# A change to a kernel

A Trainium2 kernel in Tile for eight cores. Each change is traced through the code before it is run; then its result is given, and at the end why.

## The inputs

From the reference program:

~~~python
D_MODEL = 1024
BATCH = 1
SEQ = 256
DEPTH = 2
GLA_HEADS = 4
GLA_DK = 32
GLA_DV = 64
GLA_LOWRANK = 16
GLA_GATE_TAU = 16.0
MOBA_HEADS = 8
MOBA_HD = 64
MOBA_BLOCK = 256
MOBA_TOPK = 3
MOBA_QCHUNK = 128
ROT_DIM = MOBA_HD // 4
ROPE_THETA = 500000.0
HGRN_HEADS = 4
HGRN_DK = 64
HGRN_DV = 64
LIN_CHUNK = 16
GLA_KW = GLA_HEADS * GLA_DK
GLA_VW = GLA_HEADS * GLA_DV
MOBA_W = MOBA_HEADS * MOBA_HD
HGRN_KW = HGRN_HEADS * HGRN_DK
HGRN_VW = HGRN_HEADS * HGRN_DV
MIX_WIDTH = GLA_VW + MOBA_W + HGRN_VW
IN_SPLITS = (GLA_KW, GLA_KW, GLA_VW, GLA_VW, GLA_LOWRANK,
             MOBA_W, MOBA_W, MOBA_W,
             HGRN_KW, HGRN_KW, HGRN_VW, HGRN_VW)
IN_COLS = sum(IN_SPLITS)
MOE_GROUPS = 4
MOE_EXPERTS_PER_GROUP = 4
MOE_N_EXPERTS = MOE_GROUPS * MOE_EXPERTS_PER_GROUP
MOE_TOPK = 2
MOE_FF = 512
NORM_EPS = 1e-6
kernel_name = 'hymba_style_gla_moba_hgrn2_hmoe'
_drawn_inputs = setup_float32
def setup_float32(seed: int = 0) -> dict:
    key = jax.random.key(0)
    ks = jax.random.split(key, 17)
    f32 = jnp.float32
    nrm = lambda k, shape, s: jax.random.normal(k, shape, f32) * s
    gain = lambda k, shape: 1.0 + 0.02 * jax.random.normal(k, shape, f32)
    return {
        'x': nrm(ks[0], (BATCH, SEQ, D_MODEL), 1.0),
        'attn_norm_g': gain(ks[1], (DEPTH, D_MODEL)),
        'w_in': nrm(ks[2], (DEPTH, D_MODEL, IN_COLS), D_MODEL ** -0.5),
        'gla_gk_w2': nrm(ks[3], (DEPTH, GLA_LOWRANK, GLA_KW), GLA_LOWRANK ** -0.5),
        'gla_gk_b': nrm(ks[4], (DEPTH, GLA_KW), 0.1),
        'gla_norm_g': gain(ks[5], (DEPTH, GLA_DV)),
        'moba_qnorm_g': gain(ks[6], (DEPTH, MOBA_HD)),
        'moba_knorm_g': gain(ks[7], (DEPTH, MOBA_HD)),
        'hgrn_lb_param': nrm(ks[8], (DEPTH, HGRN_KW), 1.0),
        'hgrn_norm_g': gain(ks[9], (DEPTH, HGRN_DV)),
        'w_out': nrm(ks[10], (DEPTH, MIX_WIDTH, D_MODEL), MIX_WIDTH ** -0.5),
        'ffn_norm_g': gain(ks[11], (DEPTH, D_MODEL)),
        'w_router_group': nrm(ks[12], (DEPTH, D_MODEL, MOE_GROUPS), D_MODEL ** -0.5),
        'w_router_expert': nrm(ks[13], (DEPTH, D_MODEL, MOE_N_EXPERTS), D_MODEL ** -0.5),
        'w_exp_gate': nrm(ks[14], (DEPTH, MOE_N_EXPERTS, D_MODEL, MOE_FF), D_MODEL ** -0.5),
        'w_exp_up': nrm(ks[15], (DEPTH, MOE_N_EXPERTS, D_MODEL, MOE_FF), D_MODEL ** -0.5),
        'w_exp_down': nrm(ks[16], (DEPTH, MOE_N_EXPERTS, MOE_FF, D_MODEL), MOE_FF ** -0.5),
    }
def setup_float32(seed=0):
    import zlib
    import numpy as np
    out = dict(_drawn_inputs(seed))
    spreads = {}
    factors = {'moba_qnorm_g': 4.238, 'moba_knorm_g': 6.873}
    for name, (base, spread) in spreads.items():
        noise = np.random.default_rng([zlib.crc32(name.encode()), seed]).standard_normal(out[name].shape)
        drawn = base * np.exp(spread * noise) if base else spread * noise
        out[name] = __import__('jax').numpy.asarray(drawn.astype(out[name].dtype))
    for name, factor in factors.items():
        out[name] = (out[name] * factor).astype(out[name].dtype)
    return out
def setup_inputs():
    return {k: jnp.asarray(v).astype(jnp.bfloat16) for k, v in setup_float32(0).items()}
~~~

## The kernel

This version passes the check below. Parts that the changes do not touch are left out, as marked.

~~~python
import numpy as np
import ml_dtypes
from concourse import mybir
import concourse.bass as bass
F32 = mybir.dt.float32
BF = mybir.dt.bfloat16
HF = mybir.dt.float16
ACT = mybir.ActivationFunctionType
ALU = mybir.AluOpType
AX = mybir.AxisListType
EX = ("core_a", "core_b", "hbm")
GROUPS = [list(range(8))]
EPS = 1e-6
C = 64
FLOOR = -80.0
ZZ, QQ, KF, MQ, MK, MV, VV, GG = [64 * i for i in range(8)]
def input_shard_spec():
    return {
        "w_exp_gate": (None, EX, None, None),
        "w_exp_up": (None, EX, None, None),
        "w_exp_down": (None, EX, None, None),
        "w_out": (None, None, EX),
        "w_router_group": (None, EX, None),
        "w_router_expert": (None, EX, None),
        "ffn_norm_g": (None, EX),
    }
def _tables():
    s = np.arange(128)[:, None]
    t = np.arange(128)[None, :]
    dec = np.zeros((128, 9, 128), np.float32)
    msk = np.zeros((128, 8, 128), np.float32)
    for l in range(7):
        h = 1 << l
        base = t - t % (2 * h)
        mid = base + h
        right = t >= mid
        dec[:, l, :] = np.where(right, (s >= mid) & (s <= t), (s > t) & (s < mid))
        msk[:, l, :] = (s // (2 * h) == t // (2 * h)) & (s % (2 * h) < h) & (t % (2 * h) >= h)
    dec[:, 7, :] = s > t
    dec[:, 8, :] = s <= t
    msk[:, 7, :] = s == t
    p = np.arange(128)
    mcol = np.zeros((128, 356), np.float32)
    for i in range(32):
        for slot, lv in enumerate((0, 1, 2, 3, 4, 7)):
            mcol[:, slot * 32 + i] = msk[p, lv, 32 * (p // 32) + i]
    mcol[:, 224:256] = msk[:, 5, 32:64]
    mcol[:, 256:320] = msk[:, 6, 64:128]
    mcol[:, 320:352] = msk[:, 5, 96:128]
    mcol[p, 352 + p // 32] = 1.0
    ident = (s == t).astype(np.float32)
    upper = (s < t).astype(np.float32)
    neg = np.where(t <= s, 0.0, -1e30).astype(np.float32)
    ht = np.concatenate([ident, upper, np.broadcast_to(np.arange(C)[None], (128, C)), mcol, dec.reshape(128, -1)], axis=1).astype(np.float16)
    bt = np.concatenate([ident, neg], axis=1).astype(ml_dtypes.bfloat16)
    inv = 500000.0 ** (-(np.arange(0, 16, 2, dtype=np.float32) / 16.0))
    ang = np.arange(256, dtype=np.float32)[:, None] * inv[None, :].astype(np.float32)
    cs, sn = np.cos(ang), np.sin(ang)
    cc = np.concatenate([cs, cs], 1).reshape(2, 128, 16).transpose(1, 0, 2).reshape(128, 32)
    ss = np.concatenate([-sn, sn], 1).reshape(2, 128, 16).transpose(1, 0, 2).reshape(128, 32)
    ft = np.concatenate([cc, ss], axis=1).astype(np.float32)
    co = np.zeros((8, 8 + 64), np.float32)
    for c in range(8):
        g = c < 4
# ... lines 65 to 68 left out
        if g:
            co[c, 8:8 + 32] = 1.0
    return ht, bt, ft, co
def kernel(tc, ins, outs):
    nc = tc.nc
# ... lines 74 to 84 left out
    def bcast(ap):
        return ap.partition_broadcast(128).rearrange("q a d -> q (a d)")
    with tc.sbuf_pool(name="sb", bufs=1) as sb, tc.psum_pool(name="ps", bufs=7) as ps, tc.psum_pool(name="pw", bufs=1) as pw:
        scratch = pw.tile([128, 512], F32, name="scratch")
        def bank(name, shape, dt=F32):
            return ps.tile(shape, dt, name=name, tag="bank")
        main = [True]
        NL = (1, 1)
        late = []
        def after(dma, inst):
            tc.add_manual_dep(dma.ins, inst.ins.name, mybir.DependencyInfo(mybir.DependencyClass.Sync, mybir.DependencyReason.DATA), reason="load pacing")
        def order(inst, prev):
            if not main[0]:
                return
            tc.add_manual_dep(inst.ins, prev.ins.name, mybir.DependencyInfo(mybir.DependencyClass.NoSync, mybir.DependencyReason.SCHED_ONLY), reason="issue order")
        table = [nc.scalar.preload_act_table_set("natural_log_exp_and_others")]
        xd = ins["x"][0].rearrange("(t p) d -> p t d", p=128)
        x_tm = sb.tile([128, 2, 1024], BF, name="x_tm", tag="x_tm")
        bt = sb.tile([128, bt_np.shape[1]], BF, name="bt")
        g8 = sb.tile([8, 128], BF, name="g8")
        co = sb.tile([128, 72], F32, name="co")
        w2 = sb.tile([16, 2, 32], BF, name="w2")
        ht = sb.tile([128, ht_np.shape[1]], HF, name="ht")
        ft = sb.tile([128, ft_np.shape[1]], F32, name="ft")
        NH = 256 + C + 356
        idh = ht[:, 0:128]
        upp = ht[:, 128:256]
        iota = ht[:, 256:256 + C]
        mskm = ht[:, 256 + C:256 + C + 352]
        blk = ht[:, 256 + C + 352:NH]
        decm = ht[:, NH:NH + 9 * 128]
        idb = bt[:, 0:128]
        neg = bt[:, 128:256]
        idf_t = sb.tile([128, 128], F32, name="idf")
        idf = idf_t[:]
        cosT = ft[:, 0:32].rearrange("p (t f) -> p t f", t=2)
# ... lines 121 to 123 left out
        W = [sb.tile([128, 8, 512], BF, name=f"w{l}") for l in range(2)]
        WL = [sb.tile([128, 8, 16], BF, name=f"wl{l}") for l in range(2)]
        WO = [sb.tile([128, 8, 128], BF, name=f"wo{l}") for l in range(2)]
        Wg = [[sb.tile([128, 8, 512], BF, name=f"wg{l}{e}") for e in range(2)] for l in range(2)]
        Wu = [[sb.tile([128, 8, 512], BF, name=f"wu{l}{e}") for e in range(2)] for l in range(2)]
        Wd = [[sb.tile([128, 4, 1024], BF, name=f"wd{l}{e}") for e in range(2)] for l in range(2)]
# ... lines 130 to 135 left out
        nrm = sb.tile([128, 4, 2, 64], BF, name="nrm")
        def load_norm(eng, i, nm):
            return eng.dma_start(out=nrm[:, i, :, :].rearrange("p l d -> p (l d)"), in_=bcast(ins[nm].rearrange("(o l) d -> o (l d)", o=1)))
        load_norm(nc.scalar, 0, "moba_qnorm_g")
# ... lines 140 to 149 left out
        def load_attn(l, cols):
            wi = ins["w_in"][l].rearrange("(k p) n -> p k n", p=128)
            r = []
            for col in cols:
                if col is None:
                    r.append(nc.sync.dma_start(out=WL[l][:], in_=wi[:, :, 768:784]))
                else:
                    r.append(nc.sync.dma_start(out=W[l][:, :, col:col + 64], in_=wi[:, :, bass.ds(offs[col], 64)]))
            return r
        def load_out(l):
            wod = ins["w_out"][l]
            return [
                nc.sync.dma_start(out=WO[l][0:64, 0:4, :], in_=wod[0:256, :].rearrange("(r p) n -> p r n", p=64)),
                nc.sync.dma_start(out=WO[l][0:64, 4:8, :], in_=wod[768:1024, :].rearrange("(r p) n -> p r n", p=64)),
                nc.sync.dma_start(out=WO[l][64:128, :, :], in_=wod[256:768, :].rearrange("(r p) n -> p r n", p=64)),
            ]
        def load_expert(l, e, which):
            r = []
            for nm, t, kt in (("w_exp_gate", Wg, 8), ("w_exp_up", Wu, 8), ("w_exp_down", Wd, 4)):
                if nm[6] not in which:
                    continue
                src = ins[nm][l, e].rearrange("(k p) n -> p k n", p=128)
                for hf in range(2):
                    sl = slice(hf * kt // 2, (hf + 1) * kt // 2)
                    r.append(nc.sync.dma_start(out=t[l][e][:, sl, :], in_=src[:, sl, :]))
            return r
        def snap(k):
            offs[k] = nc.sync.snap(offs[k])
# ... lines 178 to 184 left out
        gb = sb.tile([128, 2, 32], BF, name="gb")
        lbp = sb.tile([128, 2, 64], BF, name="lbp")
# ... lines 187 to 189 left out
        for k in (MQ, MK, MV, VV, GG):
            snap(k)
            load_attn(0, (k,))
        gd.append(nc.gpsimd.dma_start(out=ht[:, 0:NH], in_=ht_d[:, 0:NH]))
        gd.append(nc.gpsimd.dma_start(out=ft[:], in_=ft_d[:, :]))
        gd.append(load_norm(nc.gpsimd, 2, "gla_norm_g"))
        gd.append(load_norm(nc.gpsimd, 3, "hgrn_norm_g"))
        for p, d in zip(gd, gd[1:]):
            order(d, p)
        nc.sync.dma_start(out=lbp[:], in_=ins["hgrn_lb_param"][:, bass.ds(nc.sync.snap(head * 64), 64)].partition_broadcast(128))
        xs = sb.tile([128, 2, 128], BF, name="xs")
        nc.vector.tensor_copy(xs[:], x_tm[:, :, bass.ds(vp * 128, 128)])
        load_out(0)
        rb = sb.tile([128, 2, 20], BF, name="rb")
        nc.sync.dma_start(out=rb[:, :, 0:4], in_=ins["w_router_group"].rearrange("l p n -> p l n"))
        nc.sync.dma_start(out=rb[:, :, 4:20], in_=ins["w_router_expert"].rearrange("l p n -> p l n"))
        gf = sb.tile([128, 2], BF, name="gf")
        for i in range(2):
            nc.sync.dma_start(out=gf[:, i:i + 1], in_=ins["ffn_norm_g"][i].unsqueeze(1))
        ga = sb.tile([128, 1], BF, name="ga")
        nc.sync.dma_start(out=ga[:], in_=ins["attn_norm_g"][1, bass.ds(pid * 128, 128)].unsqueeze(1))
        load_expert(0, 0, "gu")
        late.append(load_expert(0, 1, "gu")[2:] + load_expert(0, 0, "d") + load_expert(0, 1, "d"))
        ones_h = sb.tile([128, 256], HF, name="ones_h")
        nc.vector.memset(ones_h[:], 1.0)
        ones_b = sb.tile([128, 1], BF, name="ones_b")
        nc.vector.memset(ones_b[:], 1.0)
        def rsqrt(out, in_, scale):
            i = nc.scalar.activation(out, in_, ACT.Ln, bias=EPS, scale=scale)
            order(i, table[0])
            return nc.scalar.activation(out, out, ACT.Exp, scale=-0.5)
        def exchange(*parts):
            with tc.collective(replica_groups=GROUPS, shared_outs=[d for d, _, _ in parts], sems=len(parts)) as cc:
                incs = [cc.remote_dma_broadcast_einops(d, s, remote_sem=cc.sems[i], **kw) for i, (d, s, kw) in enumerate(parts)]
                for i, (d, s, kw) in enumerate(parts):
                    cc.wait_inc(cc.sems[i], incs[i], acquire=[d])
        def warm(n, prev, wait=None, eng=None):
            for _ in range(n if main[0] else 0):
                i = (eng or nc.tensor).matmul(scratch[:, 0:256], lhsT=ones_h[:, 0:128], rhs=ones_h[:], start=True, stop=True)
                if prev is not None:
                    order(i, prev)
                if wait is not None:
                    after(i, wait)
        def bc3(ap, t=2):
            return ap.unsqueeze(1).to_broadcast([128, t, ap.shape[-1]])
        def prepare(l):
            w = W[l]
            w2m = sb.tile([16, 64], BF, name=f"w2m{l}")
# ... lines 238 to 242 left out
            wlTs = sb.tile([16, 8, 128], BF, name=f"wlTs{l}", tag="wlTs")
# ... lines 244 to 248 left out
        class Queue:
            def __init__(self, eng):
                self.eng, self.prev = eng, None
            def __getattr__(self, op):
                def call(*a, **k):
                    i = getattr(self.eng, op)(*a, **k)
                    if self.prev is not None:
                        order(i, self.prev)
                    self.prev = i
                    return i
                return call
        consts = []
        class Held:
            def __init__(self, hold):
                self.hold = hold
            def __getattr__(self, op):
                def call(*a, **k):
                    i = getattr(nc.gpsimd, op)(*a, **k)
                    if self.hold is not None:
                        order(i, self.hold)
                    return i
                return call
        def constants(l, hold=None):
            pool = Held(hold)
            zqb = sb.tile([128, 128], F32, name=f"zqb{l}")
            (nc.vector if l == 0 else pool).memset(zqb[:], 0.0)
            (nc.vector if l == 0 else pool).tensor_scalar(zqb[:, 0:32], gb[:, l, :], isG, None, op0=ALU.mult)
            ch = sb.tile([128, 64], F32, name=f"ch{l}")
            if l == 0:
                pool.memset(ch[:], 1.0)
                pool.tensor_scalar(ch[:], ch[:], isH, None, op0=ALU.mult)
            qkg = sb.tile([128, 128], F32, name=f"qkg{l}")
            pool.tensor_scalar(qkg[:, 0:64], nrm[:, 0, l, :], 0.125, None, op0=ALU.mult)
            pool.tensor_copy(qkg[:, 64:128], nrm[:, 1, l, :])
            ln_g = sb.tile([128, 64], F32, name=f"ln_g{l}")
            lt = sb.tile([128, 64], F32, name=f"ln_t{l}")
            wr = sb.tile([128, 20], F32, name=f"wr{l}")
            gff = sb.tile([128, 1], F32, name=f"gff{l}")
            fills.append((lt, ln_g, wr, gff))
            return zqb, ch, qkg, ln_g, wr, gff
        fills = []
        def constants2(l, hold=None):
            lt, ln_g, wr, gff = fills[l]
            pool = Held(hold)
            pool.tensor_scalar(lt[:], nrm[:, 2, l, :], isG, None, op0=ALU.mult)
            pool.tensor_scalar(ln_g[:], nrm[:, 3, l, :], isH, None, op0=ALU.mult)
            pool.tensor_tensor(ln_g[:], ln_g[:], lt[:], op=ALU.add)
            pool.tensor_copy(wr[:], rb[:, l, :])
            pool.tensor_copy(gff[:], gf[:, l:l + 1])
        lb = sb.tile([128, 64], F32, name="lb")
        def lower_bound(hold, hold_act):
            ch = consts[1][1]
            i = nc.gpsimd.tensor_tensor(lb[:], lbp[:, 0, :], lbp[:, 1, :], op=ALU.subtract)
            order(i, hold)
            nc.gpsimd.tensor_scalar(lb[:], lb[:], 80.0, None, op0=ALU.min)
            order(nc.scalar.activation(lb[:], lb[:], ACT.Exp), hold_act)
            nc.scalar.activation(lb[:], lb[:], ACT.Ln, bias=1.0)
            i = nc.scalar.activation(lb[:], lb[:], ACT.Exp, scale=-1.0)
            nc.gpsimd.tensor_scalar(ch[:], lb[:], -1.0, 1.0, op0=ALU.mult, op1=ALU.add)
            nc.gpsimd.tensor_scalar(ch[:], ch[:], isH, None, op0=ALU.mult)
            nc.gpsimd.tensor_scalar(lb[:], lb[:], isH, None, op0=ALU.mult)
            return i
        ssq_in = sb.tile([128, 2], F32, name="ssq_in")
        xres0 = sb.tile([128, 256], F32, name="xres0")
        gaf = sb.tile([128, 1], F32, name="gaf")
        cmax = sb.tile([128, 2], F32, name="cmax")
        g0 = sb.tile([128, 8], F32, name="g0")
        w2f_t = sb.tile([16, 128], BF, name="w2f")
        w2f = w2f_t
        nc.vector.memset(w2f[:], 0.0)
        def network():
# ... lines 320 to 326 left out
            xT0 = sb.tile([128, 8, 256], HF, name=f"xT0{sfx}", tag="all4")
# ... lines 328 to 342 left out
            if main[0]:
                scr = sb.tile([128, 1024], BF, name="scr", tag="hs")
# ... lines 345 to 349 left out
            for l in range(2):
                def T(name, shape, dt=F32, tag=None):
                    return sb.tile(shape, dt, name=f"{name}_{l}{sfx}", tag=tag or name)
# ... lines 353 to 355 left out
                pe, dv, ac, pl = (Queue(q) for q in (nc.tensor, nc.vector, nc.scalar, nc.gpsimd))
                def project(o, w0, n, ts=(0, 1), last=True):
                    for t in ts:
                        for k in range(8):
                            pe.matmul(o[:, t, :], lhsT=xT[:, k, t * 128:(t + 1) * 128], rhs=W[l][:, k, w0:w0 + n], start=(k == 0), stop=(last and k == 7))
# ... lines 361 to 363 left out
                    def low_rank(t):
                        pu = bank(f"pu{t}{sfx}", [16, 128])
                        o = slice(t * 128, (t + 1) * 128)
                        for k in range(8):
                            pe.matmul(pu[:], lhsT=WL[0][:, k, :], rhs=xT[:, k, o], start=(k == 0), stop=(k == 7))
                        ac.copy(us[:, o], pu[:])
# ... lines 370 to 391 left out
                X = T("X", [128, 2, 128])
# ... lines 393 to 395 left out
                def head(t):
                    dv.scalar_tensor_tensor(X[:, t, :], pm[:, t, :], rstd[:, t:t + 1], qkg[:], op0=ALU.mult, op1=ALU.mult)
                def key(t):
                    dv.scalar_tensor_tensor(kfm[:, t, :], pk[:, t, :], rstd[:, t:t + 1], cmask, op0=ALU.mult, op1=ALU.mult)
# ... lines 400 to 418 left out
                kk = T("kk", [128, 2, 64])
                pl.tensor_tensor(kk[:], zc[:, :, 0:64], L1[:, :, 0:64], op=ALU.add)
                mss = T("mss", [128, 2, 2])
                msq = T("msq", [128, 2, 128])
# ... lines 423 to 425 left out
                rp = T("rp", [128, 2, 2, 16])
                rq = T("rq", [128, 2, 2, 16])
                pl.tensor_tensor(rp[:], X4[:, :, :, 0:16], cosT.unsqueeze(2).to_broadcast([128, 2, 2, 16]), op=ALU.mult)
                pl.tensor_tensor(rq[:, :, :, 0:8], X4[:, :, :, 8:16], sinT[:, :, 0:8].unsqueeze(2).to_broadcast([128, 2, 2, 8]), op=ALU.mult)
                pl.tensor_tensor(rq[:, :, :, 8:16], X4[:, :, :, 0:8], sinT[:, :, 8:16].unsqueeze(2).to_broadcast([128, 2, 2, 8]), op=ALU.mult)
                pl.tensor_tensor(X4[:, :, :, 0:16], rp[:], rq[:], op=ALU.add)
                if l == 0 and main[0]:
                    constants2(0, pl.prev)
                qk = T("qk", [128, 2, 2, 64], HF)
                dv.tensor_tensor(kk[:], kk[:], bc3(ch[:]), op=ALU.mult)
                dv.tensor_scalar(sq_[:], sq_[:], isH, qG, op0=ALU.mult, op1=ALU.add)
                dv.tensor_tensor(qk[:, :, 0, :], kk[:], kfm[:], op=ALU.add)
                dv.tensor_tensor(qk[:, :, 1, :], zq[:, :, 64:128], sq_[:], op=ALU.mult)
                dv.tensor_reduce(mss[:], msq[:].rearrange("p t (a b) -> p t a b", b=64), axis=AX.X, op=ALU.add)
                dps = [bank(f"dec{l}{sfx}0", [128, 512]), bank(f"dec{l}{sfx}1", [128, 384])]
                for c, (c0, c1) in enumerate(((0, 512), (512, 896))):
                    for t in range(2):
                        pe.matmul(dps[c][64 * t:64 * t + 64, :], lhsT=la[:, t, :], rhs=decm[:, c0:c1], start=True, stop=True)
                E = T("E", [128, 7, 128], HF)
                ac.activation(E[:, 0:4, :], dps[0][:].rearrange("p (l i) -> p l i", i=128), ACT.Exp, scale=tau)
                dpx = bank(f"decx{l}{sfx}", [64, 256])
                tp = bank(f"tp{l}{sfx}", [128, 3, 128], HF)
                for a in (0, 1):
                    for t in range(2):
                        pe.transpose(tp[64 * t:64 * t + 64, a, :], qk[:, t, a, :], idh)
                for t in range(2):
                    pe.matmul(dpx[:, t * 128:(t + 1) * 128], lhsT=la[:, t, :], rhs=decm[:, 896 + t * 128:1024 + t * 128], start=True, stop=True)
                pb = bank(f"pb{l}{sfx}", [128, 2, 192])
                project(pb, MV, 192)
                ac.activation(mss[:], mss[:], ACT.Ln, bias=EPS, scale=1.0 / 64)
                ac.activation(mss[:], mss[:], ACT.Exp, scale=-0.5)
                ac.activation(E[:, 4:7, :], dps[1][:].rearrange("p (l i) -> p l i", i=128), ACT.Exp, scale=tau)
                Ex = T("Ex", [64, 2, 128], HF)
                ac.activation(Ex[:], dpx[:].rearrange("p (l i) -> p l i", i=128), ACT.Exp, scale=tau[0:64, :])
                qkT = T("qkT", [128, 3, 128], HF)
                dv.tensor_copy(qkT[:, 0:2, :], tp[:, 0:2, :])
                pe.transpose(tp[0:64, 2, :], qk[:, 1, 1, :], idh)
                QS = T("QS", [128, 7, 128], HF)
                base = qkT[:, 0:2, :]
                for lv in (5, 6, 0, 1, 2, 3, 4):
                    h = 1 << lv
                    src = bass.AP(base.tensor, base.offset, [list(base.ap[0]), [128 + h, 2], [2 * h, 64 // h], [1, h]])
                    (pl if lv >= 5 else dv).tensor_copy(QS[:, lv, :].rearrange("p (b x h) -> p x b h", x=2, h=h), src)
                qkn = T("qkn", [128, 2, 128], HF)
                dv.tensor_tensor(qkn[:].rearrange("p t (a b) -> p t a b", b=64), X4, mss[:].unsqueeze(3).to_broadcast([128, 2, 2, 64]), op=ALU.mult)
                TL = T("TL", [128, 7, 128], HF)
                dv.tensor_tensor(TL[:, 0:4, :], E[:, 0:4, :], QS[:, 0:4, :], op=ALU.mult)
                dv.tensor_tensor(TL[:, 4:7, :], E[:, 4:7, :], QS[:, 4:7, :], op=ALU.mult)
                dv.tensor_copy(qkT[0:64, 2, :], tp[0:64, 2, :])
                R = T("R", [128, 2, 64])
                vb = T("vb", [128, 2, 128], HF)
                for t in range(2):
                    ac.activation(vb[:, t, :], pb[:, t, 0:128], ACT.Copy, scale=rstd[:, t:t + 1])
                mtp = bank(f"mtp{l}{sfx}", [64, 2, 256], HF)
                for t in range(2):
                    for a in range(2):
                        pe.transpose(mtp[:, a, t * 128:(t + 1) * 128], qkn[:, t, a * 64:(a + 1) * 64], idh)
                warm(2, None, eng=pe)
                mT = T("mT", [64, 2, 256], HF)
                ac.copy(mT[:], mtp[:])
                TX = T("TX", [64, 2, 128], HF)
                dv.tensor_tensor(TX[:, 0, :], Ex[:, 0, :], qkT[0:64, 0, :], op=ALU.mult)
                dv.tensor_tensor(TX[:, 1, :], Ex[:, 1, :], qkT[0:64, 2, :], op=ALU.mult)
                for t in range(2):
                    dv.tensor_scalar(R[:, t, :], pb[:, t, 128:192], rstd[:, t:t + 1], None, op0=ALU.mult)
                gs = T("gs", [128, 2, 64])
                pl.tensor_scalar(gs[:], R[:], FLOOR, None, op0=ALU.max)
                ac.activation(gs[:], gs[:], ACT.Exp, scale=-1.0)
                SM = [T(f"SM{t}", [128, 352], HF) for t in range(2)]
                SD = [T(f"SD{t}", [128, 32], HF) for t in range(2)]
                SF = [T(f"SF{t}", [128, 4, 32], HF) for t in range(2)]
                gg = T("gg", [128, 2, 64])
                SX = T("SXs", [128, 128], HF)
                mix = T("mix", [128, 2, 128], HF)
                pr = T("pr", [128, 384], HF)
                psm = T("psm", [128, 2])
                mxn = T("mxn", [128, 2])
                def linear_scores(t):
                    sp = bank(f"S{l}{sfx}{t}", [128, 352])
                    h = slice(64 * t, 64 * t + 64)
                    for lv in range(5):
                        for b in range(4):
                            o = slice(32 * b, 32 * b + 32)
                            pe.matmul(sp[o, 32 * lv:32 * lv + 32], lhsT=TL[h, lv, o], rhs=TL[h, lv, o], start=True, stop=True)
                    for b in range(4):
                        o = slice(32 * b, 32 * b + 32)
                        pe.matmul(sp[o, 160:192], lhsT=qkT[h, 0, o], rhs=qkT[h, 1, o], start=True, stop=True)
                    pe.matmul(sp[:, 192:256], lhsT=TL[h, 5, :], rhs=TL[h, 5, 0:64], start=True, stop=True)
                    pe.matmul(sp[:, 320:352], lhsT=TL[h, 5, :], rhs=TL[h, 5, 96:128], start=True, stop=True)
                    pe.matmul(sp[:, 256:320], lhsT=TL[h, 6, :], rhs=TL[h, 6, 64:128], start=True, stop=True)
                    dv.tensor_tensor(SM[t][:], sp[:], mskm, op=ALU.mult)
                def linear_combine(t, ex):
                    with nc.allow_low_precision("one nonzero term per sum"):
                        dv.tensor_reduce(SD[t][:], SM[t][:, 0:192].rearrange("p (l i) -> p i l", i=32), axis=AX.X, op=ALU.add)
                    ex.tensor_tensor(SF[t][:], SD[t][:].unsqueeze(1).to_broadcast([128, 4, 32]), blk.unsqueeze(2).to_broadcast([128, 4, 32]), op=ALU.mult)
                linear_scores(0)
                for t in range(2):
                    n = 128 * (t + 1)
                    sc = bank(f"sc{l}{sfx}{t}", [128, 256])
                    o = sc[:, 0:n]
                    pe.matmul(o, lhsT=mT[:, 0, t * 128:(t + 1) * 128], rhs=mT[:, 1, 0:n], start=True, stop=False)
                    pe.matmul(sc[:, n - 128:n], lhsT=idb, rhs=neg, start=False, stop=True)
                    if t == 1:
                        linear_combine(0, pl)
                    dv.tensor_reduce(mxn[:, t:t + 1], o, axis=AX.X, op=ALU.max, negate=True)
                    ac.activation(pr[:, 128 * t:128 * t + n], o, ACT.Exp, bias=mxn[:, t:t + 1], accum_out=psm[:, t:t + 1])
                    if t == 0:
                        ac.activation(gs[:], gs[:], ACT.Ln, bias=1.0)
                ac.activation(gs[:], gs[:], ACT.Exp, scale=-1.0)
                sxp = bank(f"SX{l}{sfx}", [128, 128])
                pe.matmul(sxp[:], lhsT=TX[:, 0, :], rhs=TX[:, 1, :], start=True, stop=True)
                ac.copy(SX[:], sxp[:])
                linear_scores(1)
                warm(3, None, eng=pe)
                linear_combine(1, dv)
                pl.tensor_tensor(gg[:], R[:], gs[:], op=ALU.mult)
                ggi = pl.tensor_tensor(gg[:], gg[:], bc3(ln_g[:]), op=ALU.mult)
                dv.reciprocal(psm[:], psm[:])
                oss = T("oss", [128, 2])
# ... lines 545 to 547 left out
                OB = []
                def linear_values(t):
                    op = bank(f"O{l}{sfx}{t}", [128, 64])
                    v = vb[:, t, 64:128]
                    if t == 1:
                        pe.matmul(op[:], lhsT=SX[:], rhs=vb[:, 0, 64:128], start=True, stop=False)
                    pe.matmul(op[:], lhsT=SF[t][:].rearrange("p b i -> p (b i)"), rhs=v, start=(t == 0), stop=False)
                    pe.matmul(op[96:128, :], lhsT=SM[t][:, 320:352], rhs=v, start=False, stop=False)
                    pe.matmul(op[:], lhsT=SM[t][:, 192:320], rhs=v, start=False, stop=True)
                    ac.activation(osc[:], op[:], ACT.Square, scale=0.125, accum_out=oss[:, t:t + 1])
                    OB.append(op)
                linear_values(0)
                for b in range(3):
                    pti = pe.transpose(pt[:, b, :], pr[:, b * 128:(b + 1) * 128], idh)
                dv.tensor_copy(pT[:], pt[:])
                linear_values(1)
                ob = bank(f"ob{l}{sfx}", [128, 2, 64])
                pe.matmul(ob[:, 0, :], lhsT=pT[:, 0, :], rhs=vb[:, 0, 0:64], start=True, stop=True)
                for b in range(2):
                    obi = pe.matmul(ob[:, 1, :], lhsT=pT[:, 1 + b, :], rhs=vb[:, b, 0:64], start=(b == 0), stop=(b == 1))
                mixf = lambda t: dv.scalar_tensor_tensor(mix[:, t, 0:64], OB[t][:], oss[:, t:t + 1], gg[:, t, :], op0=ALU.mult, op1=ALU.mult)
                ac.activation(oss[:], oss[:], ACT.Ln, bias=EPS)
# ... lines 570 to 573 left out
                mixf(1)
                warm(2, obi)
                mxp = bank(f"mxp{l}{sfx}", [128, 2, 128], HF)
                for t in range(2):
# ... lines 578 to 612 left out
                for t in range(2):
                    nc.tensor.matmul(e2f[:, t, :], lhsT=xg[:, t * 128:(t + 1) * 128], rhs=wr[:], start=True, stop=True)
                nc.vector.tensor_copy(pay2[:], e2f[:])
                for t in range(2):
                    nc.tensor.matmul(e2s[:, t:t + 1], lhsT=sq[:, t * 128:(t + 1) * 128], rhs=ones_b[:], start=True, stop=True)
                nc.vector.tensor_copy(pay2s[:], e2s[:])
                for t in range(2):
                    e2i = nc.tensor.transpose(e2t[:, t, :], xgh[:, t * 128:(t + 1) * 128], idh)
                nc.scalar.copy(pay2x[:], e2t[:])
                all2 = T("all2", [128, 8, 2, 128], HF)
                all2l = T("all2l", [128, 8, 2, 20])
                all2s = T("all2s", [128, 8, 2])
                exchange(
                    (all2l[:], pay2[:], dict(repeat="R p t f -> S p R t f")),
                    (all2s[:], pay2s[:], dict(repeat="R p t -> S p R t")),
                    (all2[:], pay2x[:], dict(repeat="R p t f -> S p R t f")),
                )
                warm(18, e2i)
                if l == 0:
                    x1g = T("x1g", [128, 256])
                    if main[0]:
                        nc.gpsimd.tensor_scalar(x1g[:], x1[:], gaf[:], None, op0=ALU.mult)
                dv = Queue(nc.vector)
                le = T("le", [128, 2, 4])
                st_i = dv.tensor_reduce(le[:], all2l[:, :, :, bass.ds(v_group * 4 + 4, 4)].rearrange("p r t f -> p t f r"), axis=AX.X, op=ALU.add)
                if main[0]:
                    for d in late[l][NL[l]:]:
                        after(d, st_i)
                stg = T("stg", [128, 2, 4])
# ... lines 642 to 664 left out
                dv.tensor_reduce(m1[:], le[:], axis=AX.X, op=ALU.max)
                dv.tensor_tensor(wt[:], mk[:], rs2[:].unsqueeze(2).to_broadcast([128, 2, 2]), op=ALU.mult)
                pps = bank(f"pos{l}{sfx}", [128, 2, 2])
                nc.tensor.matmul(pps[:, 0, :], lhsT=upp, rhs=mk[:, 0, :], start=True, stop=True)
                nc.tensor.matmul(pps[:, 1, :], lhsT=upp, rhs=mk[:, 1, :], start=True, stop=False)
                ppi = nc.tensor.matmul(pps[:, 1, :], lhsT=ones_h[:, 0:128], rhs=mk[:, 0, :], start=False, stop=True)
                warm(12, ppi)
                nblk = 1 if main[0] else 256 // C
                if nblk > 1:
                    posc = T("posc", [128, 2, 2])
                    nc.vector.tensor_copy(posc[:], pps[:])
                for b in range(nblk):
                    posb = pps
                    if nblk > 1:
                        pob = sb.tile([128, 2, 2], F32, name=f"pob{l}{sfx}{b}", tag="pob")
                        nc.vector.tensor_scalar(pob[:], posc[:], float(-C * b), None, op0=ALU.add)
                        posb = pob
                    def T(name, shape, dt=F32, tag=None):
                        return sb.tile(shape, dt, name=f"{name}_{l}{sfx}{b}", tag=tag or name)
                    PH = T("PH", [128, 2, 2, C], HF)
                    dv.tensor_tensor(PH[:], iota.unsqueeze(1).unsqueeze(1).to_broadcast([128, 2, 2, C]), posb[:].unsqueeze(3).to_broadcast([128, 2, 2, C]), op=ALU.is_equal)
                    PG = T("PG", [128, 2, 2, C], HF)
                    def place(out, weight):
                        dv.tensor_tensor(out[:], PH[:], weight[:].unsqueeze(3).to_broadcast([128, 2, 2, C]), op=ALU.mult)
                    place(PG, wt)
                    if b == 0:
                        dv.tensor_tensor(dd[:, :, 0:4], d4[:], rs2b, op=ALU.mult)
# ... lines 692 to 694 left out
                        ddx = nc.scalar.activation(dd[:], dd[:], ACT.Exp)
                    hs = T("hs", [128, 8, 128], HF)
                    for c in range(4):
                        hp = bank(f"hp{l}{sfx}{b}{c}", [128, 2, 128])
                        for i in range(2):
                            for t in range(2):
                                nc.tensor.matmul(hp[:, i, :], lhsT=all2[:, 2 * c + i, t, :], rhs=PG[:, t].rearrange("p e c -> p (e c)"), start=(t == 0), stop=(t == 1))
                        if c % 2 == 0:
                            hsi = nc.scalar.copy(hs[:, 2 * c:2 * c + 2, :], hp[:])
                        else:
                            dv.tensor_copy(hs[:, 2 * c:2 * c + 2, :], hp[:])
                    if b == 0:
                        if l == 0 and main[0]:
                            consts.append(constants(1, st_i))
                            constants2(1, st_i)
                            lbx = lower_bound(st_i, hsi)
                        if main[0]:
                            table[0] = nc.scalar.preload_act_table_set("silu_and_others")
                            order(table[0], ddx)
                            order(table[0], hsi)
                            if l == 0:
                                order(table[0], lbx)
                        dv.tensor_tensor(dd[:, :, 4:8], dd[:, :, 4:8], sel[:], op=ALU.mult)
                        sg = T("sg", [128, 2, 2])
                        dv.tensor_reduce(sg[:], dd[:].rearrange("p t (a b) -> p t a b", b=4), axis=AX.X, op=ALU.add)
                        den = T("den", [128, 2])
                        dv.scalar_tensor_tensor(den[:], sg[:, :, 1], 1e-30, sg[:, :, 0], op0=ALU.max, op1=ALU.mult)
                        dv.reciprocal(den[:], den[:])
                        own = T("own", [128, 2, 2], HF)
                        dv.tensor_tensor(own[:], dd[:, :, bass.ds(v_first + 4, 2)], den[:].unsqueeze(2).to_broadcast([128, 2, 2]), op=ALU.mult)
                    PC = T("PC", [128, 2, 2, C], HF)
                    place(PC, own)
                    pct = bank(f"pct{l}{sfx}{b}", [128, 2, 128], HF)
                    for t in range(2):
                        nc.tensor.transpose(pct[:, t, :], PC[:, t].rearrange("p e c -> p (e c)"), idh)
                    PCT = T("PCT", [128, 256], HF)
                    pcti = nc.vector.tensor_copy(PCT[:], pct[:].rearrange("p t d -> p (t d)"))
                    at = T("at", [128, 2, 4, C], HF)
                    sl_ = T("silu", [128, 2, 4, C])
                    for e, f0, nf in ((0, 0, 4), (1, 0, 2), (1, 2, 2)):
                        gp = bank(f"gp{l}{sfx}{b}{e}{f0}", [128, nf, C])
                        up = bank(f"up{l}{sfx}{b}{e}{f0}", [128, nf, C])
                        for dst, w in ((gp, Wg[l][e]), (up, Wu[l][e])):
                            for f in range(f0, f0 + nf):
                                for k in range(8):
                                    nc.tensor.matmul(dst[:, f - f0, :], lhsT=w[:, k, f * 128:(f + 1) * 128], rhs=hs[:, k, e * C:(e + 1) * C], start=(k == 0), stop=(k == 7))
                        sil = nc.scalar.activation(sl_[:, e, f0:f0 + nf], gp[:], ACT.Silu)
                        order(sil, table[0])
                        nc.vector.tensor_tensor(at[:, e, f0:f0 + nf], sl_[:, e, f0:f0 + nf], up[:], op=ALU.mult)
                    if l == 0 and main[0]:
                        table[0] = nc.scalar.preload_act_table_set("natural_log_exp_and_others")
                        order(table[0], sil)
                    ys = T("ys", [128, 8, 128], HF)
                    yps = [bank(f"yps{l}{sfx}{b}{dh}", [128, 4, 128]) for dh in range(2)]
                    for e in range(2):
                        for dh in range(2):
                            for f in range(4):
                                ydi = nc.tensor.matmul(yps[dh][e * C:(e + 1) * C].rearrange("p a b -> p (a b)"), lhsT=at[:, e, f, :], rhs=Wd[l][e][:, f, dh * 512:(dh + 1) * 512], start=(f == 0), stop=(f == 3))
                    ysi = nc.vector.tensor_copy(ys[:, 0:4, :], yps[0][:])
                    nc.scalar.copy(ys[:, 4:8, :], yps[1][:])
                    allP = T("allP", [128, 8, 256], HF, tag="all1")
                    all3 = T("all3", [128, 8, 128], HF)
                    exchange((allP[:], PCT[:], dict(repeat="R p f -> S p R f")), (all3[:], ys[:], dict(rearrange="R p S f -> S p R f")))
                    if b + 1 < nblk:
                        xap = bank(f"xap{l}{sfx}{b}", [128, 256])
                        for r in range(8):
                            nc.tensor.matmul(xap[:], lhsT=all3[:, r, :], rhs=allP[:, r, :], start=(r == 0), stop=(r == 7))
                        nc.vector.tensor_tensor(x1[:], x1[:], xap[:], op=ALU.add)
                if l == 0 and nblk > 1:
# ... lines 764 to 831 left out
        cm1 = sb.tile([128, 1], F32, name="cm1")
        nc.vector.tensor_tensor(cm1[:], cmax[:, 0:1], cmax[:, 1:2], op=ALU.max)
        cmi = sb.tile([128, 1], mybir.dt.int32, name="cmi")
# ... lines 835 to 840 left out
~~~

## The check

Each version is built for the chip and then run in the instruction-level simulator with its race detector on. The run must end, and the outputs must be finite and agree with the reference within bounds. A version can fail by a data race, a semaphore race, a deadlock, NaN or inf, wrong values, a read of memory that it has not written, or a refusal by the build. The simulator fills memory that was never written with NaN and refuses most reads of bytes that still belong to an earlier tile. Tile gives a tile its slot at its first write; tiles of one tag take their slots in the order in which the code first writes them, while other ready work may be reordered; a deadlock over slots is found when the kernel is built. The race detector takes semaphore waits and drains, with what follows from them, as order. Queue order serves between TensorE's matmuls and transposes, except in the row-tile case below; on another engine it does not order a compute instruction's write after an earlier compute instruction's read, whatever the distance. It also counts as data races, when nothing orders them, two engines on one PSUM bank and 32-partition quadrant, reads included; two matmuls from different row tiles of one tiling mode into one bank and quadrant; and two Pool instructions in which different Q7 cores both read or both write the same 16 partitions, the cores being counted from each operand's start partition. A wait on an engine's compute instruction covers its earlier compute instructions. Most reads of SBUF or PSUM bytes last written under another tensor's name are refused, padding included.

## Change 1, to the kernel above

~~~diff
--- before.py
+++ after.py
@@ -40,14 +40,14 @@
     dec[:, 8, :] = s <= t
     msk[:, 7, :] = s == t
     p = np.arange(128)
-    mcol = np.zeros((128, 356), np.float32)
+    mcol = np.zeros((128, 324), np.float32)
     for i in range(32):
         for slot, lv in enumerate((0, 1, 2, 3, 4, 7)):
             mcol[:, slot * 32 + i] = msk[p, lv, 32 * (p // 32) + i]
     mcol[:, 224:256] = msk[:, 5, 32:64]
-    mcol[:, 256:320] = msk[:, 6, 64:128]
-    mcol[:, 320:352] = msk[:, 5, 96:128]
-    mcol[p, 352 + p // 32] = 1.0
+    mcol[0:64, 256:320] = msk[0:64, 6, 64:128]
+    mcol[64:128, 256:320] = msk[64:128, 5, 64:128]
+    mcol[p, 320 + p // 32] = 1.0
     ident = (s == t).astype(np.float32)
     upper = (s < t).astype(np.float32)
     neg = np.where(t <= s, 0.0, -1e30).astype(np.float32)
@@ -89,7 +89,7 @@
         def bank(name, shape, dt=F32):
             return ps.tile(shape, dt, name=name, tag="bank")
         main = [True]
-        NL = (1, 1)
+        NL = (2, 1)
         late = []
         def after(dma, inst):
             tc.add_manual_dep(dma.ins, inst.ins.name, mybir.DependencyInfo(mybir.DependencyClass.Sync, mybir.DependencyReason.DATA), reason="load pacing")
@@ -106,12 +106,12 @@
         w2 = sb.tile([16, 2, 32], BF, name="w2")
         ht = sb.tile([128, ht_np.shape[1]], HF, name="ht")
         ft = sb.tile([128, ft_np.shape[1]], F32, name="ft")
-        NH = 256 + C + 356
+        NH = 256 + C + 324
         idh = ht[:, 0:128]
         upp = ht[:, 128:256]
         iota = ht[:, 256:256 + C]
-        mskm = ht[:, 256 + C:256 + C + 352]
-        blk = ht[:, 256 + C + 352:NH]
+        mskm = ht[:, 256 + C:256 + C + 320]
+        blk = ht[:, 256 + C + 320:NH]
         decm = ht[:, NH:NH + 9 * 128]
         idb = bt[:, 0:128]
         neg = bt[:, 128:256]
@@ -209,7 +209,8 @@
         ga = sb.tile([128, 1], BF, name="ga")
         nc.sync.dma_start(out=ga[:], in_=ins["attn_norm_g"][1, bass.ds(pid * 128, 128)].unsqueeze(1))
         load_expert(0, 0, "gu")
-        late.append(load_expert(0, 1, "gu")[2:] + load_expert(0, 0, "d") + load_expert(0, 1, "d"))
+        e1 = load_expert(0, 1, "gu")
+        late.append(e1[1:] + load_expert(0, 0, "d") + load_expert(0, 1, "d"))
         ones_h = sb.tile([128, 256], HF, name="ones_h")
         nc.vector.memset(ones_h[:], 1.0)
         ones_b = sb.tile([128, 1], BF, name="ones_b")
@@ -429,8 +430,6 @@
                 pl.tensor_tensor(rq[:, :, :, 0:8], X4[:, :, :, 8:16], sinT[:, :, 0:8].unsqueeze(2).to_broadcast([128, 2, 2, 8]), op=ALU.mult)
                 pl.tensor_tensor(rq[:, :, :, 8:16], X4[:, :, :, 0:8], sinT[:, :, 8:16].unsqueeze(2).to_broadcast([128, 2, 2, 8]), op=ALU.mult)
                 pl.tensor_tensor(X4[:, :, :, 0:16], rp[:], rq[:], op=ALU.add)
-                if l == 0 and main[0]:
-                    constants2(0, pl.prev)
                 qk = T("qk", [128, 2, 2, 64], HF)
                 dv.tensor_tensor(kk[:], kk[:], bc3(ch[:]), op=ALU.mult)
                 dv.tensor_scalar(sq_[:], sq_[:], isH, qG, op0=ALU.mult, op1=ALU.add)
@@ -445,6 +444,7 @@
                 ac.activation(E[:, 0:4, :], dps[0][:].rearrange("p (l i) -> p l i", i=128), ACT.Exp, scale=tau)
                 dpx = bank(f"decx{l}{sfx}", [64, 256])
                 tp = bank(f"tp{l}{sfx}", [128, 3, 128], HF)
+                warm(6, None, eng=pe)
                 for a in (0, 1):
                     for t in range(2):
                         pe.transpose(tp[64 * t:64 * t + 64, a, :], qk[:, t, a, :], idh)
@@ -459,7 +459,6 @@
                 ac.activation(Ex[:], dpx[:].rearrange("p (l i) -> p l i", i=128), ACT.Exp, scale=tau[0:64, :])
                 qkT = T("qkT", [128, 3, 128], HF)
                 dv.tensor_copy(qkT[:, 0:2, :], tp[:, 0:2, :])
-                pe.transpose(tp[0:64, 2, :], qk[:, 1, 1, :], idh)
                 QS = T("QS", [128, 7, 128], HF)
                 base = qkT[:, 0:2, :]
                 for lv in (5, 6, 0, 1, 2, 3, 4):
@@ -480,7 +479,8 @@
                 for t in range(2):
                     for a in range(2):
                         pe.transpose(mtp[:, a, t * 128:(t + 1) * 128], qkn[:, t, a * 64:(a + 1) * 64], idh)
-                warm(2, None, eng=pe)
+                pe.transpose(tp[0:64, 2, :], qk[:, 1, 1, :], idh)
+                warm(3, None, eng=pe)
                 mT = T("mT", [64, 2, 256], HF)
                 ac.copy(mT[:], mtp[:])
                 TX = T("TX", [64, 2, 128], HF)
@@ -490,8 +490,10 @@
                     dv.tensor_scalar(R[:, t, :], pb[:, t, 128:192], rstd[:, t:t + 1], None, op0=ALU.mult)
                 gs = T("gs", [128, 2, 64])
                 pl.tensor_scalar(gs[:], R[:], FLOOR, None, op0=ALU.max)
+                if l == 0 and main[0]:
+                    constants2(0, pl.prev)
                 ac.activation(gs[:], gs[:], ACT.Exp, scale=-1.0)
-                SM = [T(f"SM{t}", [128, 352], HF) for t in range(2)]
+                SM = [T(f"SM{t}", [128, 320], HF) for t in range(2)]
                 SD = [T(f"SD{t}", [128, 32], HF) for t in range(2)]
                 SF = [T(f"SF{t}", [128, 4, 32], HF) for t in range(2)]
                 gg = T("gg", [128, 2, 64])
@@ -501,7 +503,7 @@
                 psm = T("psm", [128, 2])
                 mxn = T("mxn", [128, 2])
                 def linear_scores(t):
-                    sp = bank(f"S{l}{sfx}{t}", [128, 352])
+                    sp = bank(f"S{l}{sfx}{t}", [128, 320])
                     h = slice(64 * t, 64 * t + 64)
                     for lv in range(5):
                         for b in range(4):
@@ -511,8 +513,8 @@
                         o = slice(32 * b, 32 * b + 32)
                         pe.matmul(sp[o, 160:192], lhsT=qkT[h, 0, o], rhs=qkT[h, 1, o], start=True, stop=True)
                     pe.matmul(sp[:, 192:256], lhsT=TL[h, 5, :], rhs=TL[h, 5, 0:64], start=True, stop=True)
-                    pe.matmul(sp[:, 320:352], lhsT=TL[h, 5, :], rhs=TL[h, 5, 96:128], start=True, stop=True)
-                    pe.matmul(sp[:, 256:320], lhsT=TL[h, 6, :], rhs=TL[h, 6, 64:128], start=True, stop=True)
+                    pe.matmul(sp[0:64, 256:320], lhsT=TL[h, 6, 0:64], rhs=TL[h, 6, 64:128], start=True, stop=True)
+                    pe.matmul(sp[64:128, 256:320], lhsT=TL[h, 5, 64:128], rhs=TL[h, 5, 64:128], start=True, stop=True)
                     dv.tensor_tensor(SM[t][:], sp[:], mskm, op=ALU.mult)
                 def linear_combine(t, ex):
                     with nc.allow_low_precision("one nonzero term per sum"):
@@ -552,7 +554,6 @@
                     if t == 1:
                         pe.matmul(op[:], lhsT=SX[:], rhs=vb[:, 0, 64:128], start=True, stop=False)
                     pe.matmul(op[:], lhsT=SF[t][:].rearrange("p b i -> p (b i)"), rhs=v, start=(t == 0), stop=False)
-                    pe.matmul(op[96:128, :], lhsT=SM[t][:, 320:352], rhs=v, start=False, stop=False)
                     pe.matmul(op[:], lhsT=SM[t][:, 192:320], rhs=v, start=False, stop=True)
                     ac.activation(osc[:], op[:], ACT.Square, scale=0.125, accum_out=oss[:, t:t + 1])
                     OB.append(op)
@@ -627,7 +628,7 @@
                     (all2s[:], pay2s[:], dict(repeat="R p t -> S p R t")),
                     (all2[:], pay2x[:], dict(repeat="R p t f -> S p R t f")),
                 )
-                warm(18, e2i)
+                warm(12, e2i)
                 if l == 0:
                     x1g = T("x1g", [128, 256])
                     if main[0]:
@@ -668,7 +669,7 @@
                 nc.tensor.matmul(pps[:, 0, :], lhsT=upp, rhs=mk[:, 0, :], start=True, stop=True)
                 nc.tensor.matmul(pps[:, 1, :], lhsT=upp, rhs=mk[:, 1, :], start=True, stop=False)
                 ppi = nc.tensor.matmul(pps[:, 1, :], lhsT=ones_h[:, 0:128], rhs=mk[:, 0, :], start=False, stop=True)
-                warm(12, ppi)
+                warm(8, ppi)
                 nblk = 1 if main[0] else 256 // C
                 if nblk > 1:
                     posc = T("posc", [128, 2, 2])
@@ -698,11 +699,12 @@
                         hp = bank(f"hp{l}{sfx}{b}{c}", [128, 2, 128])
                         for i in range(2):
                             for t in range(2):
-                                nc.tensor.matmul(hp[:, i, :], lhsT=all2[:, 2 * c + i, t, :], rhs=PG[:, t].rearrange("p e c -> p (e c)"), start=(t == 0), stop=(t == 1))
+                                hpi = nc.tensor.matmul(hp[:, i, :], lhsT=all2[:, 2 * c + i, t, :], rhs=PG[:, t].rearrange("p e c -> p (e c)"), start=(t == 0), stop=(t == 1))
                         if c % 2 == 0:
                             hsi = nc.scalar.copy(hs[:, 2 * c:2 * c + 2, :], hp[:])
                         else:
                             dv.tensor_copy(hs[:, 2 * c:2 * c + 2, :], hp[:])
+                    warm(5, hpi)
                     if b == 0:
                         if l == 0 and main[0]:
                             consts.append(constants(1, st_i))
@@ -724,11 +726,6 @@
                         dv.tensor_tensor(own[:], dd[:, :, bass.ds(v_first + 4, 2)], den[:].unsqueeze(2).to_broadcast([128, 2, 2]), op=ALU.mult)
                     PC = T("PC", [128, 2, 2, C], HF)
                     place(PC, own)
-                    pct = bank(f"pct{l}{sfx}{b}", [128, 2, 128], HF)
-                    for t in range(2):
-                        nc.tensor.transpose(pct[:, t, :], PC[:, t].rearrange("p e c -> p (e c)"), idh)
-                    PCT = T("PCT", [128, 256], HF)
-                    pcti = nc.vector.tensor_copy(PCT[:], pct[:].rearrange("p t d -> p (t d)"))
                     at = T("at", [128, 2, 4, C], HF)
                     sl_ = T("silu", [128, 2, 4, C])
                     for e, f0, nf in ((0, 0, 4), (1, 0, 2), (1, 2, 2)):
@@ -737,7 +734,13 @@
                         for dst, w in ((gp, Wg[l][e]), (up, Wu[l][e])):
                             for f in range(f0, f0 + nf):
                                 for k in range(8):
-                                    nc.tensor.matmul(dst[:, f - f0, :], lhsT=w[:, k, f * 128:(f + 1) * 128], rhs=hs[:, k, e * C:(e + 1) * C], start=(k == 0), stop=(k == 7))
+                                    gui = nc.tensor.matmul(dst[:, f - f0, :], lhsT=w[:, k, f * 128:(f + 1) * 128], rhs=hs[:, k, e * C:(e + 1) * C], start=(k == 0), stop=(k == 7))
+                        if e == 0:
+                            pct = bank(f"pct{l}{sfx}{b}", [128, 2, 128], HF)
+                            for t in range(2):
+                                order(nc.tensor.transpose(pct[:, t, :], PC[:, t].rearrange("p e c -> p (e c)"), idh), gui)
+                            PCT = T("PCT", [128, 256], HF)
+                            pcti = nc.vector.tensor_copy(PCT[:], pct[:].rearrange("p t d -> p (t d)"))
                         sil = nc.scalar.activation(sl_[:, e, f0:f0 + nf], gp[:], ACT.Silu)
                         order(sil, table[0])
                         nc.vector.tensor_tensor(at[:, e, f0:f0 + nf], sl_[:, e, f0:f0 + nf], up[:], op=ALU.mult)
~~~

### Trace

1. The hunks, in order.
   - `_tables`: mask table 356 → 324 columns; columns 256:320 split by partition half; `blk` source at column 320.
   - `NL` (1, 1) → (2, 1).
   - `NH`, `mskm`, `blk` resized to 324, 320 and column 320 on.
   - `late[0]` takes `e1[1:]` in place of `[2:]`.
   - `constants2(0, pl.prev)` removed after the rotary ops; it reappears after the `gs` max.
   - `warm(6, None, eng=pe)` before the `tp` transposes (bank `scratch`).
   - `pe.transpose(tp[0:64, 2, :], qk[:, 1, 1, :], idh)` removed ahead of `QS`; it reappears after the `mtp` transposes; `warm(2)` becomes `warm(3)`.
   - `SM`, `sp`: 352 → 320 columns; the two last score matmuls become half-height.
   - The `op[96:128, :]` matmul is removed.
   - `warm` 18 → 12 and 12 → 8; a new `warm(5, hpi)`.
   - `pct`/`PCT` move into the expert loop at `e == 0`.

2. Mask layout. 6 slots × 32 = 192 columns, 192:224 zero, 224:256 level 5 for t = 32..63, 256:320 for t = 64..127, four block columns 320:324: total 324. `NH = 256 + 64 + 324 = 644`, `mskm` is 320:640, `blk` 640:644, `decm` starts at 644, which matches the concatenation in `_tables`. The loading DMA `ht[:, 0:NH]` follows `NH`; the load of the remainder is in left-out lines.

3. Does folding level 5 into columns 256:320 keep the sums? Level 6 is nonzero only for s < 64, t >= 64, so rows 64:128 of that column range held zeros before. Level 5 on t = 64..127 is nonzero only for s = 64..95, t = 96..127, all inside rows 64:128. The removed matmul added exactly those entries to `op[96:128, :]`. Now `SM[t][:, 192:320]` as lhsT carries s as contraction and column 64 + (t − 64) as output row t, so the same terms enter once. The values agree.

4. Is every element of `sp` written before `SM[t]` reads it? Columns 0:160 come from 5 levels × 4 quadrant blocks, 160:192 from the four diagonal blocks, 192:256 from a 128-row matmul, 256:320 from rows 0:64 and rows 64:128. That covers 128 × 320. Each is a single start-and-stop matmul, and the Trainium skill says that `first_mm` clears bits and not data, so earlier columns survive. All operands of one call sit on partitions `h`, so a bank sees one row group (0:64 for t = 0, 64:128 for t = 1); the output starts 0 and 64 are legal column positions. 320 fp32 are 1280 bytes, within one bank.

5. `op` accumulation after the removal. For t = 0: `SF` with start, then `SM[:, 192:320]` with stop. For t = 1: `SX` with start, `SF`, `SM`. The group still opens and closes correctly.

6. Does the pacing change make a cycle? `load_expert(0, 1, "gu")` returns four DMAs: gate 0, gate 1, up 0, up 1. Formerly `late[0][1:]` was up 1 and four down loads; now `late[0][2:]` is again up 1 and the same four. Those tied to `st_i` are unchanged. Gate 1 joins up 0 in the first part, whose pacing is in left-out lines. On the sync queue gate 1 stands directly in front of up 0, so if both are held by the same instruction, nothing new queues behind a wait. No fault is visible.

7. `constants2(0, ...)` writes `lt`, `ln_g`, `wr`, `gff`. Does a printed line between the old and the new place read them? The lines from `qk` to `gs` name none of the four; the first printed reader is `bc3(ln_g[:])` in `ggi`, later in the code. `pl.prev` is the `gs` max, a Pool instruction already issued. Operands are SBUF tiles, legal for Pool, and all start at partition 0. Closed by the position of `ggi`.

8. The moved transpose. Who writes `tp[0:64, 2, :]`? The earlier transposes run `for a in (0, 1)` and `for t in range(2)`: (a=0,t=0) partitions 0:64 plane 0; (0,1) partitions 64:128 plane 0; (1,0) and (1,1) the same for plane 1. Plane 2 is touched by none. Its sole writer is `pe.transpose(tp[0:64, 2, :], qk[:, 1, 1, :], idh)`.

9. Who reads plane 2? `dv.tensor_copy(qkT[0:64, 2, :], tp[0:64, 2, :])`. Has it moved too? It stands straight after the two `TL` products and ahead of `R`, `vb` and `mtp = bank(...)`. No hunk contains it: one ends about `for lv in (5, 6, ...)` and the next begins at the `mtp` transposes. So the code order is now: copy out of plane 2, then `mtp` transposes, then the transpose that fills plane 2.

10. Could the scheduler still put the transpose first? Dependencies are tracked from the accesses in code order, so a read that precedes a write gives a write-after-read edge: the transpose has to wait for the copy. Reordering of ready work cannot reverse it. For the data of `tp`, the copy itself depends only on the writers seen up to then, planes 0 and 1.

11. What do the bytes hold? `tp` is `[128, 3, 128]` fp16, 768 bytes in a 2 KiB bank of tag `bank`, seven slots. Plane 2 is bytes 512:768 of partitions 0:64, and the Trainium skill states that TensorE transposes write only the elements of their output. So these bytes are unwritten under the name `tp`: either never written, or left by an earlier bank tile such as the projections of this layer. The check refuses a read of either. This occurs in the first `l == 0` pass, on every core and every schedule. Were it tolerated, `TX[:, 1, :]` would multiply `Ex` by that stale plane and spoil `SX`.

12. Does the late writer hang? It needs only `qk`, `idh` and the finished copy; `mtp` needs `qkn`, which does not use plane 2. Banks from `dps` on are dps0, dps1, dpx, tp, pb, mtp: six of seven. No cycle.

13. `pct` after the `e == 0` matmuls: `PC` is placed earlier by `dv`; `gui` is set by then; the branch runs once, as only (0, 0, 4) has `e == 0`. `PCT` is written before `exchange` reads it. The added `warm` calls write `scratch`, which no printed line reads, from TensorE alone. These close.

14. Weighing: masks, score halves, pacing, constants and `pct` hold in the printed lines. One fault is certain on every schedule: `qkT[0:64, 2, :]` is copied from a plane of `tp` whose only writer now comes later in the code. The forecast is a refusal of that read of bytes not written under `tp`, met before any wrong value or NaN can reach an output.

Verdict before the run: it reads memory that it has not written, or goes out of bounds (chance of passing: 3 in 100).

### Result

The version read memory that it had not written, or went out of bounds.

~~~text
concourse.bass_interp.WorkerFailure: Worker process crashed during simulation: 1 (exit code 1), 2 (exit code 1), 3 (exit code 1), 4 (exit code 1), 5 (exit code 1), 6 (exit code 1), 7 (exit code 1), 8 (exit code 1)
Worker 1 raised RuntimeError: Attempt to read data for psum tensor tp0_394 (id: 14) accessed memory that's uninitialized
(The other workers' errors are in this exception's `raised`, and on stderr.)
~~~

## Trying a fix

Steps 8 to 11 found it: `tp0_394` is the bank `tp{l}{sfx}` of layer 0, and the refused read is the plane 2 copy, reported by workers 1 to 8. A repair has to put that copy behind the moved transpose, which leaves the transpose where the change wants it.

~~~diff
--- before.py
+++ after.py
@@ -471,5 +471,4 @@
                 dv.tensor_tensor(TL[:, 0:4, :], E[:, 0:4, :], QS[:, 0:4, :], op=ALU.mult)
                 dv.tensor_tensor(TL[:, 4:7, :], E[:, 4:7, :], QS[:, 4:7, :], op=ALU.mult)
-                dv.tensor_copy(qkT[0:64, 2, :], tp[0:64, 2, :])
                 R = T("R", [128, 2, 64])
                 vb = T("vb", [128, 2, 128], HF)
@@ -484,4 +483,5 @@
                 mT = T("mT", [64, 2, 256], HF)
                 ac.copy(mT[:], mtp[:])
+                dv.tensor_copy(qkT[0:64, 2, :], tp[0:64, 2, :])
                 TX = T("TX", [64, 2, 128], HF)
                 dv.tensor_tensor(TX[:, 0, :], Ex[:, 0, :], qkT[0:64, 0, :], op=ALU.mult)
~~~

The copy now follows the sole writer of plane 2 and precedes `TX[:, 1, :]`, its only printed reader. `tp` stays live longer, but tp, pb, mtp, dps0, dps1 and dpx are six of seven slots, and the first score bank is the seventh. The transpose needs nothing from the later vector queue, so no cycle appears. What remains is a fault hidden until now, such as the load pacing in left-out lines. Chance of passing: 88 in 100.

The patched version passed the check.

The patched version passed in the simulator, which confirms the cause; it was not run on a chip. The try's "reported by workers 1 to 8" is false: eight workers crashed, but only worker 1's error is printed. The patch cures the fault and keeps the moved transpose. It gives up the copy's early place. No other printed place has the slip.

## Why change 1 failed

The deciding rule, from the check, is that most reads of memory that was never written are refused, this copy's among them; Tile takes its dependencies from code order, so it guards such a read against the later write and never supplies the data. In the kernel before the change the copy was safe because the transpose stood before `QS`.

By the code a chip would be harmed: nothing recopies plane 2, so stale bytes go through `TX[:, 1, :]` into `SX`.

The trace in hindsight. The forecast was right, by the right cause; steps 8 to 10 decided it. Step 11 is false in "the Trainium skill states that TensorE transposes write only the elements of their output": it states that 2-byte transposes write two slots as one 4-byte word, which keeps to the output here because runs of 128 are even, unit-step and aligned. Step 12 is false in "It needs only `qk`, `idh` and the finished copy": in the main pass, through `pe`, `order` also places it behind the preceding `mtp` transpose, which needs `qkn`; the no-cycle finding stands. The message says `uninitialized`: of step 11's two alternatives, never written or left by an earlier bank tile, the first held. Step 6 rested on left-out pacing, step 2 on a left-out load; the patched version keeps both, and the simulator accepted them.

To carry over. When a write to part of a tile is moved later in Tile code, find every read of that part that needs its data and check that each still follows the write in code order, since dependencies follow that order and a read left ahead gets whatever the bytes held before.
